# A change to a kernel

A Trainium2 kernel in raw Bass. Each change is traced through the code before it is run; then its result is given, and at the end why.

## The inputs

From the reference program:

~~~python
D_MODEL = 2048
BATCH = 1
SEQ = 512
DEPTH = 1
DN_HEADS = 8
DN_HEAD_DIM = 128
DN_WIDTH = DN_HEADS * DN_HEAD_DIM
CONV_WIDTH = 4
CHUNK = 64
DA_HEADS = 4
DA_HEAD_DIM = 128
DA_V_DIM = 2 * DA_HEAD_DIM
DA_QK_WIDTH = DA_HEADS * 2 * DA_HEAD_DIM
DA_WIDTH = DA_HEADS * DA_V_DIM
Q_BLOCK = 128
D_MIX = DN_WIDTH + DA_WIDTH
OFF_DN_QKV = 0
OFF_DN_Z = OFF_DN_QKV + 3 * DN_WIDTH
OFF_DN_B = OFF_DN_Z + DN_WIDTH
OFF_DN_A = OFF_DN_B + DN_HEADS
OFF_DA_Q = OFF_DN_A + DN_HEADS
OFF_DA_K = OFF_DA_Q + DA_QK_WIDTH
OFF_DA_V = OFF_DA_K + DA_QK_WIDTH
D_IN = OFF_DA_V + DA_WIDTH
D_FF = (((8 * D_MODEL + 2) // 3 + 255) // 256) * 256
EPS = 1e-6
kernel_name = "hymba_gdn_diffattn_alibi_swiglu"
_drawn_inputs = setup_inputs
def setup_inputs(seed: int = 0) -> dict:
    key = jax.random.key(seed)
    ks = jax.random.split(key, 20)
    f32 = jnp.float32
    L = DEPTH
    def nrm(k, shape, scale):
        return jax.random.normal(k, shape, f32) * scale
    dt = jnp.exp(jax.random.uniform(ks[5], (L, DN_HEADS), f32, math.log(1e-3), math.log(1e-1)))
    return {
        "x": nrm(ks[0], (BATCH, SEQ, D_MODEL), 1.0),
        "attn_norm_w": 1.0 + nrm(ks[1], (L, D_MODEL), 0.02),
        "w_in": nrm(ks[2], (L, D_MODEL, D_IN), D_MODEL ** -0.5),
        "conv_w": nrm(ks[3], (L, CONV_WIDTH, 3 * DN_WIDTH), CONV_WIDTH ** -0.5),
        "a_log": jnp.log(jax.random.uniform(ks[4], (L, DN_HEADS), f32, 1.0, 16.0)),
        "dt_bias": dt + jnp.log(-jnp.expm1(-dt)),
        "dn_norm_w": 1.0 + nrm(ks[6], (L, DN_HEAD_DIM), 0.02),
        "lam_q1": nrm(ks[7], (L, DA_HEAD_DIM), 0.1),
        "lam_k1": nrm(ks[8], (L, DA_HEAD_DIM), 0.1),
        "lam_q2": nrm(ks[9], (L, DA_HEAD_DIM), 0.1),
        "lam_k2": nrm(ks[10], (L, DA_HEAD_DIM), 0.1),
        "da_norm_w": 1.0 + nrm(ks[11], (L, DA_V_DIM), 0.02),
        "w_out": nrm(ks[12], (L, D_MIX, D_MODEL), D_MIX ** -0.5),
        "ffn_norm_w": 1.0 + nrm(ks[13], (L, D_MODEL), 0.02),
        "w_gate": nrm(ks[14], (L, D_MODEL, D_FF), D_MODEL ** -0.5),
        "w_up": nrm(ks[15], (L, D_MODEL, D_FF), D_MODEL ** -0.5),
        "w_down": nrm(ks[16], (L, D_FF, D_MODEL), D_FF ** -0.5),
        "final_norm_w": 1.0 + nrm(ks[17], (D_MODEL,), 0.02),
    }
def setup_inputs(seed=0):
    import zlib
    import numpy as np
    out = dict(_drawn_inputs(seed))
    spreads = {}
    factors = {'dn_norm_w': 7.511,
     'lam_k1': 3.54,
     'lam_q2': 3.453,
     'da_norm_w': 5.502,
     'ffn_norm_w': 4.393,
     'final_norm_w': 2.827}
    for name, (base, spread) in spreads.items():
        noise = np.random.default_rng([zlib.crc32(name.encode()), seed]).standard_normal(out[name].shape)
        drawn = base * np.exp(spread * noise) if base else spread * noise
        out[name] = __import__('jax').numpy.asarray(drawn.astype(out[name].dtype))
    for name, factor in factors.items():
        out[name] = (out[name] * factor).astype(out[name].dtype)
    return out
~~~

## The kernel

This version passes the check below. Parts that the changes do not touch are left out, as marked.

~~~python
import math
from contextlib import ExitStack
import concourse.bass as bass
from concourse import mybir
F32 = mybir.dt.float32
F32R = mybir.dt.float32r
ACT = mybir.ActivationFunctionType
ALU = mybir.AluOpType
AX = mybir.AxisListType
P = 128
T = 512
D = 2048
TB = T // P
KT = D // P
DN_HEADS, DA_HEADS = 8, 4
TAPS = 4
# ... lines 17 to 19 left out
OFF_B = OFF_Z + DN_WIDTH
OFF_Q = OFF_B + 2 * DN_HEADS
OFF_K = OFF_Q + DA_HEADS * 2 * P
OFF_V = OFF_K + DA_HEADS * 2 * P
# ... lines 24 to 28 left out
SLOTS = 4
LEAD = 3
CHUNKS = 4
FF_GROUPS = D_FF // (4 * P)
U_HEADS = 1
U_ATT = U_HEADS + 4 * DN_HEADS
U_OUT = U_ATT + 6 * DA_HEADS
# ... lines 36 to 45 left out
DN_DVE = (["k", "q", "columns", "gaps", "gap_end", "decay_mask", "decay_beta", "m", "a",
           "bv", "k_dec", "chunk_decay", "q_dec", "x0"]
          + [s for l in range(1, 6) for s in (f"x{l}", f"y{l}")] + ["y6"]
# ... lines 49 to 55 stand in the diff
AT_DVE = (["bias"] + [s for i in range(8) for s in (f"score{i}", f"max{i}")] + ["rsum", "rsum_lam"]
# ... lines 57 to 60 left out
def after(steps, head, name):
    return head * len(steps) + steps.index(name) + 1 + FIRST[id(steps)]
CONSTS = 3 + 3 * 7 + 2 + DA_HEADS
FIRST = {id(DN_PE): 0, id(DN_ACT): 0, id(DN_DVE): 1, id(DN_POOL): 0, id(AT_PE): 0, id(AT_ACT): 0, id(AT_DVE): 1}
def all_done(steps, heads):
    return heads * len(steps) + FIRST[id(steps)]
def build(nc, x, attn_norm_w, w_in, conv_w, a_log, dt_bias, dn_norm_w, lam_q1, lam_k1, lam_q2, lam_k2,
          da_norm_w, w_out, ffn_norm_w, w_gate, w_up, w_down, final_norm_w, out):
    stack = ExitStack()
    def sb(name, shape, dt=F32, where=stack):
        return where.enter_context(nc.sbuf_tensor(name, shape, dt))
    def sem(name):
        return stack.enter_context(nc.semaphore(name))
    with stack:
        bank = [stack.enter_context(nc.psum_tensor(f"bank{i}", [P, 512], F32)) for i in range(8)]
# ... lines 76 to 78 left out
        h_high = sb("h_high", [P, KT, T], F32R)
        h_low = sb("h_low", [P, KT, T], F32R)
        x1 = sb("x1", [P, TB, D])
        mix = x1[:].rearrange("p t (k n) -> p (t k) n", n=T)
        ident = sb("ident", [P, P])
        ones = sb("ones", [P, P])
        part_sq = sb("part_sq", [P, TB, 4])
        ones_r = sb("ones_r", [P, P], F32R)
        small = sb("small", [P, 64])
        conv_rows = sb("conv_rows", [P, P])
        conv_t = sb("conv_t", [P, TAPS, 3, DN_HEADS])
        dn_w = sb("dn_w", [P, 1])
        da_w = sb("da_w", [P, 2])
        lam_v = sb("lam_v", [P, 4, P])
# ... lines 93 to 103 left out
        dt_col = small[:, 18:19]
        alog_col = small[:, 19:20]
        heads = ExitStack()
        stack.enter_context(heads)
        pre = sb("pre", [P, 6, T], where=heads)
# ... lines 109 to 124 left out
        level_m, mxs = sq, rs[:, 1, :]
        k_tiles = lambda view, a: view[:, a:a + 2, :]
        qk_sq = k_tiles(mix, 8)
        q_dec, k_dec, bv, m_t = (mix[:, k, :] for k in range(10, 14))
# ... lines 129 to 133 left out
        xi, yi = d("xi", [P, T]), d("yi", [P, T])
# ... lines 135 to 138 left out
        attention = ExitStack()
        heads.enter_context(attention)
        a = lambda name, shape: sb(name, shape, where=attention)
        v_tok = a("v_tok", [P, TB, 2 * P])
# ... lines 143 to 148 stand in the diff
        neg_max = a("neg_max", [P, 8])
# ... lines 150 to 155 left out
        w_row = sb("w_row", [P, D], where=norms)
        turning = ExitStack()
        norms.enter_context(turning)
        xn = sb("xn", [P, TB, D], where=turning)
# ... lines 160 to 174 left out
        chunks_done = sem("chunks_done")
        x_landed = [sem(f"x_landed{t}") for t in range(TB)]
        row_landed = sem("row_landed")
        params_landed = sem("params_landed")
        const_step = sem("const_step")
        dve_const = sem("dve_const")
        norm_sq = sem("norm_sq")
        norm_log = sem("norm_log")
# ... lines 183 to 188 stand in the diff
        norm_turned = sem("norm_turned")
        norm_high = sem("norm_high")
        norm_low = sem("norm_low")
        conv_first = sem("conv_first")
        conv_tap = sem("conv_tap")
        pre_ready = sem("pre_ready")
        att_pre_ready = sem("att_pre_ready")
# ... lines 196 to 211 left out
        qk_high_ready = sem("qk_high_ready")
# ... lines 213 to 218 stand in the diff
        gate_ready = sem("gate_ready")
        hid_ready = sem("hid_ready")
        hid_high_ready = sem("hid_high_ready")
        hid_low_ready = sem("hid_low_ready")
        stored = sem("stored")
        by_k = lambda w: w[0].rearrange("(k p) n -> p k n", p=P)
        in_v, gate_v, up_v = by_k(w_in), by_k(w_gate), by_k(w_up)
        out_v, down_v = by_k(w_out), by_k(w_down)
# ... lines 227 to 238 stand in the diff
            return scale * (base + j) + plus + i * (per * scale)
        def last_halves(span, j):
            return isinstance(span[1], int) and count(span, j + LEAD) >= HALVES
        def half_done(eng, span, j):
            eng.wait_ge(chunks_done, count(span, j + 1, CHUNKS))
# ... lines 244 to 247 left out
        S_OUT0 = (2 * U_OUT, 0, 4)
# ... lines 249 to 254 left out
        by_chunk = lambda t: t.rearrange("p (c i) -> p c i", c=TB)
        @block.sync
        def _(sp):
            def load(u, slot, src, blocks=KT):
                if not isinstance(u, int) or u >= 2:
                    sp.wait_ge(w_low_ready, 2 * u - 2)
                sp.dma_start(raw[:, slot, :].rearrange("p (k n) -> p k n", k=blocks), src
                             ).then_inc(raw_landed[slot], 16)
            def columns(view, col):
                return view[:, :, bass.ds(col, P)]
            def load_head(h):
                for j, kind in enumerate("qkvz"):
# ... lines 267 to 273 stand in the diff
                         out_v[:, 8 * half_k + 4 * j:8 * half_k + 4 * j + 4, bass.ds(g * T, T)], 4)
            def load_pair(u, n, fb):
                load(u, U_FF % 2, columns(gate_v, n * (4 * P) + fb * P))
                load(u + 1, 1 - U_FF % 2, columns(up_v, n * (4 * P) + fb * P))
            def load_down(u, n):
                for c in range(4):
                    load(u + c, (U_FF + c) % 2, down_v[:, bass.ds(n * 4, 4), c * T:(c + 1) * T], 4)
            for t in range(TB):
                sp.dma_start(x1[:, t, :], x[0, t * P:(t + 1) * P, :]).then_inc(x_landed[t], 16)
# ... lines 283 to 288 stand in the diff
            with sp.Fori(0, DA_HEADS) as n:
# ... lines 290 to 309 left out
        def _(pool):
# ... lines 311 to 333 left out
                                     pattern=[[-1, T]], channel_multiplier=1))
# ... lines 335 to 340 stand in the diff
                pool.wait_ge(pre_ready, 4 * h + 2)
                if not isinstance(h, int):
# ... lines 343 to 346 left out
            def head_levels(h):
# ... lines 348 to 350 left out
                pool.tensor_tensor(by_chunk(yi[:]), ident[:].rearrange("p (c i) -> p c i", c=1).to_broadcast([P, TB, P]),
                                   by_chunk(level_m[:, 0, :]), ALU.subtract).then_inc(dn_pool, 1)
                for l in range(1, 6):
                    if l >= 3:
                        pool.wait_ge(dn_pe, after(DN_PE, h, f"mx{l - 2}"))
                    if l == 2:
                        pool.wait_ge(dn_pool, after(DN_POOL, h, "y0"))
                    pool.tensor_tensor(by_chunk(level_m[:, l % 2, :]), by_chunk(m_t), mask(l), ALU.mult
                                       ).then_inc(dn_pool, 1)
            squares(0)
            with pool.Fori(1, DN_HEADS) as h:
# ... lines 362 to 367 stand in the diff
            def high(span, j, by_block=False):
                if last_halves(span, j):
                    return
                s = span[0] + j + LEAD
                act.wait_ge(raw_landed[(s // 2) % 2], 16 * (s // 4 + 1) + span[1] * (span[2] * 4))
                if by_block:
                    act.wait_ge(chunks_done, CHUNKS * span[0] + CHUNKS * 3 + (j + LEAD - SLOTS) + 1)
                elif not isinstance(span[1], int) or s >= SLOTS:
                    half_done(act, span, j + LEAD - SLOTS)
                A(w_high[:, s % SLOTS, :], raw[:, (s // 2) % 2, (s % 2) * HALF:(s % 2 + 1) * HALF], ACT.Copy
                  ).then_inc(w_high_ready, 1)
            def rstds(r, i, two):
# ... lines 380 to 385 left out
# ... lines 386 to 394 stand in the diff
            def group_square(to, t, g, added, squared):
                act.wait_ge(out_added, added)
                act.wait_ge(norm_sq, squared)
                A(to[:], x1[:, t, bass.ds(g * T, T)], ACT.Square, accum_out=part_sq[:, t, bass.ds(g, 1)]
                  ).then_inc(norm_sq, 1)
# ... lines 400 to 420 stand in the diff
            act.wait_ge(params_landed, PARAMS)
            A(rate, alog_col, ACT.Exp).then_inc(lam_act, 1)
# ... lines 423 to 457 left out
            def dn(gap, h):
                def pe(name):
                    act.wait_ge(dn_pe, after(DN_PE, h, name))
# ... lines 461 to 464 left out
                if gap == 2:
# ... lines 466 to 468 left out
                    A(q_dec, bank[4][:], ACT.Exp).then_inc(dn_act, 1)
                    A(ends[:, 1, :], ends[:, 0, :], ACT.Exp).then_inc(dn_act, 1)
# ... lines 471 to 478 stand in the diff
                    if gap == 19 + 3 * c:
                        pe(f"vn{c}")
                        A(v_new[:, c % 2, :], bank[6][:, c * P:(c + 1) * P], ACT.Copy).then_inc(dn_act, 1)
# ... lines 482 to 506 left out
            def att_out(n, u):
# ... lines 508 to 529 stand in the diff
                        act.wait_ge(at_dve, after(AT_DVE, n, f"max{i}"))
                        e = ex[:, m, ex_block(qb)]
                        A(e, e, ACT.Exp, bias=neg_max[:, i:i + 1], accum_out=row_sum[:, i:i + 1]).then_inc(at_act, 1)
                for k in range(TB):
                    if gap == 22 + 2 * k:
                        pe(f"p_turn{k}")
                        w = (TB - k) * P
                        A(p_t[:, PT_OFF[k]:PT_OFF[k] + w], bank[2 + k % 2][:, 0:w], ACT.Copy).then_inc(at_act, 1)
                if gap == 31:
# ... lines 539 to 545 stand in the diff
                    A(att_rs[:, 1, :], att_rs[:, 0, :], ACT.Exp, scale=-0.5).then_inc(at_act, 1)
# ... lines 547 to 575 left out
            def att_window(n, before):
                span = S_ATT(n)
                for gap in range(12 * CHUNKS):
# ... lines 579 to 588 left out
                    else:
                        if gap == 0:
                            half_done(act, span, -1)
# ... lines 592 to 610 stand in the diff
                att(gap, DA_HEADS - 1)
# ... lines 612 to 629 left out
            for t in range(TB):
                if t == 3:
                    for j in (1, 2):
                        high(S_OUT1_LAST, j, by_block=True)
                group_square(squares_out, t, 3, 28 + t + 1, TB + 12 + t)
# ... lines 635 to 641 stand in the diff
                A(gate_act[:, fb % 2, :], bank[2 + 2 * (fb % 2)][:], ACT.Silu).then_inc(gate_ready, 1)
# ... lines 643 to 649 stand in the diff
                high(S_FF0, j)
# ... lines 651 to 675 left out
            for t in range(TB):
                for c in (2, 3):
# ... lines 678 to 684 stand in the diff
            V = nc.vector
            def low(span, j):
                if last_halves(span, j):
                    return
                s = span[0] + j + LEAD
                dve.wait_ge(w_high_ready, count(span, j + LEAD + 1))
                V.tensor_tensor(w_low[:, s % SLOTS, :], raw[:, (s // 2) % 2, (s % 2) * HALF:(s % 2 + 1) * HALF],
                                w_high[:, s % SLOTS, :].bitcast(F32), ALU.subtract).then_inc(w_low_ready, 1)
# ... lines 693 to 698 left out
            def times_row(r, t, cols_of):
                V.tensor_tensor(xn[:, t, cols_of], x1[:, t, cols_of], w_row[:, cols_of], ALU.mult).then_inc(norm_scaled, 1)
            def diagonals(r, pair):
                dve.wait_ge(norm_rstd, 2 * r + pair + 1)
                for t in (2 * pair, 2 * pair + 1):
                    V.tensor_scalar(diag[:, t, :], ident[:], rstd[:, t:t + 1], None, ALU.mult).then_inc(norm_diag, 1)
# ... lines 705 to 726 stand in the diff
                V.tensor_tensor(lam_v[:, 2 * i, :], lam_v[:, 2 * i, :], lam_v[:, 2 * i + 1, :], ALU.mult).then_inc(lam_step, 1)
# ... lines 728 to 795 left out
            def dn(gap, h):
                def pe(name):
                    dve.wait_ge(dn_pe, after(DN_PE, h, name))
                def act(name):
                    dve.wait_ge(dn_act, after(DN_ACT, h, name))
# ... lines 801 to 842 left out
                if gap == 5:
                    dve.wait_ge(dn_pool, after(DN_POOL, h, "y0"))
                    V.transpose(xi[:], yi[:]).then_inc(dn_dve, 1)
                for l in range(1, 7):
# ... lines 847 to 860 stand in the diff
                            V.tensor_tensor(to, to, turned, ALU.subtract).then_inc(dn_dve, 1)
                for c in range(TB):
                    at = slice(c * P, (c + 1) * P)
# ... lines 864 to 881 left out
            def att(gap, n):
                def act(name):
                    dve.wait_ge(at_act, after(AT_ACT, n, name))
                def own(name):
# ... lines 886 to 892 stand in the diff
                        dve.wait_ge(at_pe, after(AT_PE, n, f"score{i}"))
# ... lines 894 to 906 left out
                for q in range(TB):
                    if gap == 18 + q // 2:
                        V.tensor_scalar(ex[:, 1, ex_block(q)], ex[:, 1, ex_block(q)], inv_sum[:, 4 + q:5 + q], None,
                                        ALU.mult).then_inc(at_dve, 1)
                        own(f"p_low{q}")
# ... lines 912 to 918 stand in the diff
                            to = att_o[:, e, :]
                        else:
                            to = mix[:, bass.ds(2 * n + DN_HEADS + e, 1), :].rearrange("p a n -> p (a n)")
# ... lines 922 to 963 left out
            def mix_split(k):
                dve.wait_ge(mix_high, k // 2 + 1)
                V.tensor_tensor(h_low[:, k:k + 2, :], mix[:, k:k + 2, :], h_high[:, k:k + 2, :].bitcast(F32),
                                ALU.subtract).then_inc(mix_low, 1)
# ... lines 968 to 1001 left out
            for t in range(TB):
# ... lines 1003 to 1007 left out
                if t % 2 == 1:
# ... lines 1009 to 1015 stand in the diff
                                ).then_inc(hid_ready, 1)
            def hidden_low(n, fb):
# ... lines 1018 to 1070 left out
        def _(pe):
            M = nc.tensor.matmul
            def turn(out_ap, in_ap, n=P):
                return nc.tensor.transpose(out_ap, in_ap, ident[0:n, 0:n])
            def three(out_ap, stat, mov, start, stop):
                M(out_ap, stat[0], mov[0], start=start, stop=False, skip_group_check=True)
                M(out_ap, stat[0], mov[1], start=False, stop=False, skip_group_check=True)
                return M(out_ap, stat[1], mov[0], start=False, stop=stop, skip_group_check=True)
            def weights(slot, at):
                return w_high[:, slot, at], w_low[:, slot, at]
            def half_ready(span, j):
                pe.wait_ge(w_low_ready, count(span, j + 1))
            def column_chunk(span, j, c, b, part):
                slot = (span[0] + j) % SLOTS
                if c == 0:
                    half_ready(span, j)
                for kk in (2 * c, 2 * c + 1):
                    k = 8 * part + kk
# ... lines 1089 to 1094 stand in the diff
                    half_ready(span, j)
                for kk in range(2):
                    last = three(bank[OUT_BANKS[t] if b is None else b][:], tuple(a[:, k0 + kk, t * P:(t + 1) * P] for a in acts),
                                 weights(slot, slice(kk * T, (kk + 1) * T)), start and kk == 0, stop and kk == 1)
                last.then_inc(chunks_done, 1)
            pe.wait_ge(const_step, CONSTS)
# ... lines 1101 to 1107 stand in the diff
                        if r == 1 and t == 1 and g == 0:
                            pe.wait_ge(out_added, 32)
                        if t >= 2:
                            pe.wait_ge(norm_low, 16 * r + 4 * (t - 2) + g + 1)
                        for k in range(4):
                            at = slice((4 * g + k) * P, (4 * g + k + 1) * P)
# ... lines 1114 to 1122 stand in the diff
                for i, rows in enumerate((gates, betas)):
                    for c in range(TB):
                        last = turn(bank[2][:, (4 * i + c) * 16:(4 * i + c + 1) * 16], rows[:, c * P:(c + 1) * P], 16)
# ... lines 1126 to 1134 left out
            def dn(gap, h):
                def act(name):
                    pe.wait_ge(dn_act, after(DN_ACT, h, name))
# ... lines 1138 to 1141 left out
                def chunks(b, stat, mov):
                    for c in range(TB):
# ... lines 1144 to 1149 stand in the diff
                    last.then_inc(dn_pe, 1)
# ... lines 1151 to 1172 left out
                for l in range(1, 7):
                    if gap == 5 + 2 * l:
                        if l < 6:
                            pool(f"level{l}")
                        if l == 1:
# ... lines 1178 to 1185 stand in the diff
                        act(f"mx{l}")
                        if l == 1:
# ... lines 1188 to 1197 stand in the diff
                    at = slice(c * P, (c + 1) * P)
# ... lines 1199 to 1215 left out
            def att(gap, n):
                def act(name):
# ... lines 1218 to 1237 stand in the diff
                          start=True, stop=True).then_inc(at_pe, 1)
# ... lines 1239 to 1248 left out
                if gap in (30, 31):
                    e = gap - 30
                    act("p3")
                    for k in range(TB):
                        w = (TB - k) * P
# ... lines 1254 to 1263 stand in the diff
                    pe.wait_ge(conv_tap, 9 * h)
# ... lines 1265 to 1292 left out
            def att_window(n, before):
# ... lines 1294 to 1309 stand in the diff
                    else:
                        att(gap, before)
            att_window(0, None)
# ... lines 1313 to 1330 stand in the diff
                    for t in range(TB):
# ... lines 1332 to 1334 left out
            for t in range(TB):
# ... lines 1336 to 1352 stand in the diff
                        row_chunk(span, j0 + j, t, (hid_high, hid_low), 2 * (j % 2), j % 2 == 0, j % 2 == 1)
            for fb in range(4):
# ... lines 1355 to 1384 left out
~~~

## The check

Each version is built for the chip and then run in the instruction-level simulator with its race detector on. The run must end, and the outputs must be finite and agree with the reference within bounds. A version can fail by a data race, a semaphore race, a deadlock, NaN or inf, wrong values, a read of memory that it has not written, or a refusal by the build. The simulator fills memory that was never written with NaN and refuses most reads of bytes that still belong to an earlier tile.

## Change 1, to the kernel above

~~~diff
--- before.py
+++ after.py
@@ -49,7 +49,7 @@
           + ["s0"] + [s for c in (1, 2) for s in (f"r{c}", f"s{c}")] + ["r3", "o_scaled", "o"])
 DN_POOL = ["level0", "y0"] + [f"level{l}" for l in range(1, 6)]
 SC = [(m, qb) for m in range(2) for qb in range(TB)]
-AT_PE = (["v_turn0", "v_turn1"] + [f"score{i}" for i in range(8)] + [f"p_turn{k}" for k in range(TB)]
+AT_PE = ([f"score{i}" for i in range(8)] + [f"p_turn{k}" for k in range(TB)]
          + ["pv0", "pv1", "squares"])
 AT_ACT = (["v0", "v1"] + [f"exp{i}" for i in range(8)] + [f"p{k}" for k in range(TB)]
           + ["square0", "square1", "log", "rstd"])
@@ -143,6 +143,8 @@
         ex = a("ex", [P, 2, EXP_WIDTH])
         p_t = a("p_t", [P, EXP_WIDTH])
         bias_h = a("bias_h", [P, T])
+        att_sum_high = sb("att_sum_high", [P, T], F32R, where=attention)
+        att_sum_low = sb("att_sum_low", [P, T], F32R, where=attention)
         att_sq = a("att_sq", [P, 2, T])
         att_rs = a("att_rs", [P, 2, T])
         att_o = a("att_o", [P, 2, T])
@@ -183,6 +185,7 @@
         norm_rstd = sem("norm_rstd")
         norm_sum = sem("norm_sum")
         norm_scaled = sem("norm_scaled")
+        norm_scaled2 = sem("norm_scaled2")
         norm_diag = sem("norm_diag")
         out_scaled_act = sem("out_scaled_act")
         out_scaled = sem("out_scaled")
@@ -213,6 +216,9 @@
         qk_low_ready = sem("qk_low_ready")
         dn_pe, dn_act, dn_dve, dn_pool = sem("dn_pe"), sem("dn_act"), sem("dn_dve"), sem("dn_pool")
         at_pe, at_act, at_dve = sem("at_pe"), sem("at_act"), sem("at_dve")
+        att_summed = sem("att_summed")
+        att_sum_high_ready = sem("att_sum_high_ready")
+        att_sum_low_ready = sem("att_sum_low_ready")
         mix_high = sem("mix_high")
         mix_low = sem("mix_low")
         out_added = sem("out_added")
@@ -227,12 +233,13 @@
         def in_column(kind, head):
             return {"q": 0, "k": DN_WIDTH, "v": 2 * DN_WIDTH, "z": OFF_Z}[kind] + head * P
         def att_column(u, head):
-            return (OFF_V, OFF_V + P, OFF_Q, OFF_K, OFF_Q + P, OFF_K + P)[u] + head * 2 * P
-        OUT_BANKS = (0, 1, 6, 7)
+            return (None, None, OFF_Q, OFF_K, OFF_Q + P, OFF_K + P)[u] + head * 2 * P
+        OUT_BANKS = (1, 7, 6, 0)
+        ATT_BANKS = (1, 7, 0, 7, 1, 0)
         PAIR = (slice(0, 2), slice(2, 4))
         ADDED_END = 32 + 16 * (FF_GROUPS - 1)
         END_BANKS = (OUT_BANKS[0:2], OUT_BANKS[2:4])
-        NORM_BANKS = ((2, 3, 4, 5), OUT_BANKS)
+        NORM_BANKS = ((2, 3, 4, 5), (0, 1, 6, 7))
         block = stack.enter_context(nc.Block())
         def count(span, j, scale=1, plus=0):
             base, i, per = span
@@ -267,7 +274,11 @@
                     load(4 * h + U_HEADS + j, (U_HEADS + j) % 2, columns(in_v, in_column(kind, h)))
             def load_attention(n):
                 for j in range(6):
-                    load(6 * n + U_ATT + j, (U_ATT + j) % 2, columns(in_v, att_column(j, n)))
+                    if j < 2:
+                        load(6 * n + U_ATT + j, (U_ATT + j) % 2,
+                             in_v[:, 8 * j:8 * j + 8, bass.ds(OFF_V + n * (2 * P), 2 * P)], KT // 2)
+                    else:
+                        load(6 * n + U_ATT + j, (U_ATT + j) % 2, columns(in_v, att_column(j, n)))
             def load_out(g, half_k):
                 for j in range(2):
                     load(2 * g + U_OUT + 8 * half_k + j, (U_OUT + j) % 2,
@@ -283,6 +294,16 @@
                 if t == 1:
                     sp.dma_start(w_row[:], attn_norm_w[0:1, :].to_broadcast([P, D])).then_inc(row_landed, 16)
             load(0, 0, columns(in_v, OFF_B))
+            sp.wait_ge(dve_const, 2)
+            sp.dma_start(conv_rows[0:TAPS * 24, :], conv_w[0].rearrange("t (b c) -> (t b) c", c=P)).then_inc(params_landed, 16)
+            sp.dma_start(dn_w[:], dn_norm_w[0].rearrange("(c a) -> c a", a=1)).then_inc(params_landed, 16)
+            for e in range(2):
+                sp.dma_start(da_w[:, e:e + 1], da_norm_w[0, e * P:(e + 1) * P].rearrange("(c a) -> c a", a=1)
+                              ).then_inc(params_landed, 16)
+            for i, v in enumerate((lam_q1, lam_k1, lam_q2, lam_k2)):
+                sp.dma_start(lam_v[:, i, :], v[0:1, :].to_broadcast([P, P])).then_inc(params_landed, 16)
+            sp.dma_start(dt_col[8:16, :], dt_bias[0].rearrange("(c a) -> c a", a=1)).then_inc(params_landed, 16)
+            sp.dma_start(alog_col[8:16, :], a_log[0].rearrange("(c a) -> c a", a=1)).then_inc(params_landed, 16)
             load_head(0)
             with sp.Fori(1, DN_HEADS) as h:
                 load_head(h)
@@ -335,6 +356,9 @@
             for n in range(DA_HEADS):
                 const(pool.memset(slopes[:, n:n + 1], 2.0 ** (-8.0 * (n + 1) / DA_HEADS)))
             assert steps[0] == CONSTS
+            pool.wait_ge(x_landed[2], 16)
+            pool.wait_ge(row_landed, 16)
+            pool.tensor_tensor(xn[:, 2, :], x1[:, 2, :], w_row[:], ALU.mult).then_inc(norm_scaled2, 1)
             def mask(l):
                 return levels[:, l:l + 1, :].to_broadcast([P, TB, P])
             def squares(h):
@@ -362,6 +386,12 @@
                 head_levels(h - 1)
                 squares(h)
             head_levels(DN_HEADS - 1)
+            with pool.Fori(0, DA_HEADS) as n:
+                pool.wait_ge(at_act, after(AT_ACT, n, "square1"))
+                pool.tensor_tensor(att_sq[:, 0, :], att_sq[:, 0, :], att_sq[:, 1, :], ALU.add).then_inc(att_summed, 1)
+                pool.wait_ge(att_sum_high_ready, n + 1)
+                pool.tensor_tensor(att_sum_low[:], att_sq[:, 0, :], att_sum_high[:].bitcast(F32), ALU.subtract
+                                   ).then_inc(att_sum_low_ready, 1)
         @block.scalar
         def _(act):
             A = nc.scalar.activation
@@ -386,9 +416,8 @@
                 A(rstd_log[:, two], sum_sq[:, two], ACT.Ln, scale=1.0 / D, bias=EPS).then_inc(norm_log, 1)
                 act.wait_ge(norm_log, 2 * r + i + 1)
                 A(rstd[:, two], rstd_log[:, two], ACT.Exp, scale=-0.5).then_inc(norm_rstd, 1)
-            def high_parts(r):
-                for t in range(TB):
-                    for g in range(4):
+            def high_parts(r, t, groups=range(4)):
+                for g in groups:
                         act.wait_ge(norm_turned, 16 * r + 4 * t + g + 1)
                         A(h_high[:, 4 * g:4 * g + 4, t * P:(t + 1) * P],
                           bank[NORM_BANKS[t % 2][g]][:].rearrange("p (k i) -> p k i", k=4), ACT.Copy).then_inc(norm_high, 1)
@@ -400,21 +429,18 @@
             act.wait_ge(dve_const, 2)
             for pair in range(2):
                 for t in (2 * pair, 2 * pair + 1):
+                    if t == 3:
+                        high_parts(0, 0, range(2))
                     act.wait_ge(x_landed[t], 16)
                     A(h_low[:, 4 * t:4 * t + 4, :].rearrange("p k n -> p (k n)"), x1[:, t, :], ACT.Square,
                       accum_out=sum_sq[:, t:t + 1]).then_inc(norm_sq, 1)
                 rstds(0, pair, PAIR[pair])
-            act.dma_start(conv_rows[0:TAPS * 24, :], conv_w[0].rearrange("t (b c) -> (t b) c", c=P)).then_inc(params_landed, 16)
-            act.dma_start(dn_w[:], dn_norm_w[0].rearrange("(c a) -> c a", a=1)).then_inc(params_landed, 16)
-            for e in range(2):
-                act.dma_start(da_w[:, e:e + 1], da_norm_w[0, e * P:(e + 1) * P].rearrange("(c a) -> c a", a=1)
-                              ).then_inc(params_landed, 16)
-            for i, v in enumerate((lam_q1, lam_k1, lam_q2, lam_k2)):
-                act.dma_start(lam_v[:, i, :], v[0:1, :].to_broadcast([P, P])).then_inc(params_landed, 16)
-            act.dma_start(dt_col[8:16, :], dt_bias[0].rearrange("(c a) -> c a", a=1)).then_inc(params_landed, 16)
-            act.dma_start(alog_col[8:16, :], a_log[0].rearrange("(c a) -> c a", a=1)).then_inc(params_landed, 16)
-            high_parts(0)
-            for j in range(-LEAD, 0):
+            high_parts(0, 0, range(2, 4))
+            high_parts(0, 1)
+            high((0, 0, 4), -LEAD)
+            high_parts(0, 2)
+            high_parts(0, 3)
+            for j in range(1 - LEAD, 0):
                 high((0, 0, 4), j)
             act.wait_ge(lam_step, 4)
             A(lam_exp, lam_dot, ACT.Exp).then_inc(lam_act, 1)
@@ -471,8 +497,11 @@
                 for l in range(1, 7):
                     if gap == 5 + 2 * l:
                         pe(f"mx{l}")
-                        if l < 6:
+                        if l < 5:
                             A(mxs, bank[3][:], ACT.Copy).then_inc(dn_act, 1)
+                        elif l == 5:
+                            A(mxs[32:64, 0:T // 2], bank[3][0:32, 0:T // 2], ACT.Copy)
+                            A(mxs[96:P, 0:T // 2], bank[3][32:64, 0:T // 2], ACT.Copy).then_inc(dn_act, 1)
                         else:
                             A(mxs[64:P, 0:T // 2], bank[3][0:64, 0:T // 2], ACT.Copy).then_inc(dn_act, 1)
                 for c in range(TB):
@@ -508,22 +537,26 @@
                 if u == 5:
                     pass
                 elif not isinstance(n, int) or n > 0:
-                    reader = ("v_turn0", "v_turn1", "score3", "score3", "score7")[u]
-                    act.wait_ge(at_pe, after(AT_PE, n - 1, reader))
+                    if u < 2:
+                        act.wait_ge(at_act, after(AT_ACT, n - 1, f"v{u}"))
+                    else:
+                        act.wait_ge(at_pe, after(AT_PE, n - 1, ("score3", "score3", "score7")[u - 2]))
                 elif u < 2:
                     act.wait_ge(dn_dve, after(DN_DVE, DN_HEADS - 1, "q"))
                 elif u == 2:
                     act.wait_ge(dn_pe, after(DN_PE, DN_HEADS - 1, "v_turn"))
                 elif u == 3:
                     act.wait_ge(dn_dve, all_done(DN_DVE, DN_HEADS))
-                A(pre[:, u, :], bank[(U_ATT + u) % 2][:], ACT.Copy).then_inc(att_pre_ready, 1)
+                A(pre[:, u, :], bank[ATT_BANKS[u]][:], ACT.Copy).then_inc(att_pre_ready, 1)
             def att(gap, n):
                 def pe(name):
                     act.wait_ge(at_pe, after(AT_PE, n, name))
                 if gap == 0:
+                    act.wait_ge(at_dve, all_done(AT_DVE, n))
+                    act.wait_ge(dn_dve, all_done(DN_DVE, DN_HEADS))
+                    act.wait_ge(att_pre_ready, 6 * n + 2)
                     for e in range(2):
-                        pe(f"v_turn{e}")
-                        A(v_tok[:, :, e * P:(e + 1) * P], bank[2 + e][:].rearrange("p (b c) -> p b c", b=TB), ACT.Copy
+                        A(v_tok[:, 2 * e:2 * e + 2, :].rearrange("p b c -> p (b c)"), pre[:, e, :], ACT.Copy
                           ).then_inc(at_act, 1)
                 for i, (m, qb) in enumerate(SC):
                     if gap == 2 + 2 * i:
@@ -539,7 +572,10 @@
                     for e in range(2):
                         pe(f"pv{e}")
                         A(att_sq[:, e, :], bank[4 + e][:], ACT.Square).then_inc(at_act, 1)
-                if gap == 33:
+                if gap == 32:
+                    act.wait_ge(att_summed, n + 1)
+                    A(att_sum_high[:], att_sq[:, 0, :], ACT.Copy).then_inc(att_sum_high_ready, 1)
+                if gap == 34:
                     pe("squares")
                     A(att_rs[:, 0, :], bank[2][:], ACT.Ln, scale=1.0 / (2 * P), bias=EPS).then_inc(at_act, 1)
                     act.wait_ge(at_act, after(AT_ACT, n, "log"))
@@ -592,19 +628,20 @@
                             att_out(before, 5)
                         att(gap, before)
                     for u in range(5):
-                        if gap == 8 * (u + 1) + 1:
-                            half_done(act, span, 2 * u + 1)
+                        if gap == max(8 * (u + 1), 16) + 1:
+                            half_done(act, span, max(2 * u + 1, 3))
                             att_out(n, u)
             att_window(0, None)
             with act.Fori(1, DA_HEADS) as n:
                 att_window(n, n - 1)
+            def mix_split(k):
+                A(h_high[:, k:k + 2, :], mix[:, k:k + 2, :], ACT.Copy).then_inc(mix_high, 1)
+            half_done(act, S_OUT0, -2)
+            act.wait_ge(at_dve, all_done(AT_DVE, DA_HEADS - 1))
+            mix_split(0)
+            mix_split(2)
             half_done(act, S_OUT0, -1)
             att_out(DA_HEADS - 1, 5)
-            act.wait_ge(at_dve, all_done(AT_DVE, DA_HEADS - 1))
-            def mix_split(k):
-                A(h_high[:, k:k + 2, :], mix[:, k:k + 2, :], ACT.Copy).then_inc(mix_high, 1)
-            mix_split(0)
-            mix_split(2)
             for gap in range(16 * CHUNKS):
                 if gap % CHUNKS == 0:
                     high(S_OUT0, gap // CHUNKS)
@@ -635,7 +672,8 @@
                 if t % 2 == 1:
                     rstds(1, t // 2, PAIR[t // 2])
             high(S_OUT1_LAST, 3, by_block=True)
-            high_parts(1)
+            for t in range(TB):
+                high_parts(1, t)
             def gate_out(n, fb):
                 if not isinstance(n, int) or 4 * n + fb >= 2:
                     act.wait_ge(hid_ready, 4 * n + fb - 1)
@@ -643,7 +681,7 @@
             def hidden_high(n, fb):
                 act.wait_ge(hid_ready, 4 * n + fb + 1)
                 A(hid_high[:, fb, :], hidden[:, fb % 2, :], ACT.Copy).then_inc(hid_high_ready, 1)
-            act.wait_ge(norm_scaled, TB + 16)
+            act.wait_ge(norm_scaled, TB - 1 + 16)
             act.dma_start(w_row[:], final_norm_w.rearrange("(a n) -> a n", a=1).to_broadcast([P, D])
                           ).then_inc(row_landed, 16)
             for j in range(16):
@@ -678,7 +716,7 @@
                     group_square(last_squares, t, c, ADDED_END + 8 + 2 * t + c - 1, TB + 16 + 8 + 2 * t + c - 2)
                 rstds(2, t, slice(t, t + 1))
                 act.wait_ge(norm_rstd, 4 + t + 1)
-                act.wait_ge(norm_scaled, TB + 16 + 8)
+                act.wait_ge(norm_scaled, TB - 1 + 16 + 8)
                 A(x1[:, t, 0:D // 2], x1[:, t, 0:D // 2], ACT.Copy, scale=rstd[:, t:t + 1]).then_inc(out_scaled_act, 1)
         @block.vector
         def _(dve):
@@ -705,22 +743,27 @@
             def sums(two, n):
                 dve.wait_ge(norm_sq, n)
                 V.tensor_reduce(sum_sq[:, two], part_sq[:, two, :], AX.X, ALU.add).then_inc(norm_sum, 1)
-            def low_parts(r):
-                for t in range(TB):
-                    for g in range(4):
+            def low_parts(r, t, groups=range(4)):
+                for g in groups:
                         dve.wait_ge(norm_high, 16 * r + 4 * t + g + 1)
                         at = (slice(None), slice(4 * g, 4 * g + 4), slice(t * P, (t + 1) * P))
                         V.tensor_tensor(h_low[at], bank[NORM_BANKS[t % 2][g]][:].rearrange("p (k i) -> p k i", k=4),
                                         h_high[at].bitcast(F32), ALU.subtract).then_inc(norm_low, 1)
             dve.wait_ge(row_landed, 16)
             dve.wait_ge(const_step, 2)
-            for pair in range(2):
-                for t in (2 * pair, 2 * pair + 1):
-                    dve.wait_ge(x_landed[t], 16)
-                    times_row(0, t, slice(0, D))
-                diagonals(0, pair)
-            low_parts(0)
-            for j in range(-LEAD, 0):
+            for t in (0, 1, 3):
+                dve.wait_ge(x_landed[t], 16)
+                times_row(0, t, slice(0, D))
+                if t == 0:
+                    diagonals(0, 0)
+            low_parts(0, 0, range(2))
+            diagonals(0, 1)
+            low_parts(0, 0, range(2, 4))
+            low_parts(0, 1)
+            low((0, 0, 4), -LEAD)
+            low_parts(0, 2)
+            low_parts(0, 3)
+            for j in range(1 - LEAD, 0):
                 low((0, 0, 4), j)
             dve.wait_ge(params_landed, PARAMS)
             for i in range(2):
@@ -847,14 +890,23 @@
                     if gap == 6 + 2 * l:
                         if l < 6:
                             pe(f"xmx{l}")
-                            V.tensor_tensor(xi[:], xi[:], bank[4][:], ALU.subtract).then_inc(dn_dve, 1)
+                            if l < 5:
+                                to, joined = xi[:], bank[4][:]
+                            else:
+                                to = by_chunk(xi[32:64, :])[:, :, 0:32]
+                                joined = by_chunk(bank[4][0:32, 0:P])
+                            V.tensor_tensor(to, to, joined, ALU.subtract).then_inc(dn_dve, 1)
                         if l < 5:
                             own(f"x{l}")
                             V.transpose(yi[:], xi[:]).then_inc(dn_dve, 1)
                         else:
                             pe(f"xmx_turn{l}")
                             if l == 5:
-                                to, turned = yi[:], bank[5][:]
+                                for i in range(2):
+                                    to = by_chunk(yi[64 * i:64 * i + 32, :])[:, :, 64 * i + 32:64 * i + 64]
+                                    turned = by_chunk(bank[5][32 * i:32 * i + 32, 0:T // 2])[:, :, 32 * i:32 * i + 32]
+                                    if i == 0:
+                                        V.tensor_tensor(to, to, turned, ALU.subtract)
                             else:
                                 to = by_chunk(yi[0:64, :])[:, :, 64:P]
                                 turned = by_chunk(bank[5][0:64, 0:T // 2])
@@ -886,7 +938,6 @@
                     dve.wait_ge(at_dve, after(AT_DVE, n, name))
                 if gap == 0:
                     dve.wait_ge(const_step, CONSTS)
-                    dve.wait_ge(at_pe, after(AT_PE, n, "v_turn1"))
                     V.tensor_scalar(bias_h[:], base_bias[:], slopes[:, bass.ds(n, 1)], None, ALU.mult).then_inc(at_dve, 1)
                 for i, (m, qb) in enumerate(SC):
                     if gap == 1 + 2 * i:
@@ -912,7 +963,7 @@
                         V.scalar_tensor_tensor(out=ex[:, 0, ex_block(q)], in0=ex[:, 0, ex_block(q)],
                                                scalar=inv_sum[:, q:q + 1], in1=ex[:, 1, ex_block(q)],
                                                op0=ALU.mult, op1=ALU.subtract).then_inc(at_dve, 1)
-                if gap == 33:
+                if gap == 34:
                     act("rstd")
                     for e in range(2):
                         if isinstance(n, int):
@@ -1009,7 +1060,8 @@
                     sums(PAIR[t // 2], TB + 12 + t + 1)
                     diagonals(1, t // 2)
             low(S_OUT1_LAST, 3)
-            low_parts(1)
+            for t in range(TB):
+                low_parts(1, t)
             def product(n, fb):
                 dve.wait_ge(gate_ready, 4 * n + fb + 1)
                 V.tensor_tensor(hidden[:, fb % 2, :], gate_act[:, fb % 2, :], bank[3 + 2 * (fb % 2)][:], ALU.mult
@@ -1089,6 +1141,16 @@
                     last = three(bank[b][:], weights(slot, slice(kk * P, (kk + 1) * P)), (h_high[:, k, :], h_low[:, k, :]),
                                  k == 0, k == KT - 1)
                 last.then_inc(chunks_done, 1)
+            def value_chunk(span, j, c):
+                slot = (span[0] + j) % SLOTS
+                if c == 0:
+                    half_ready(span, j)
+                k = CHUNKS * j + c
+                for t in range(TB):
+                    at = slice(t % 2 * 2 * P, (t % 2 + 1) * 2 * P)
+                    last = three(bank[ATT_BANKS[t // 2]][:, at], tuple(h[:, k, t * P:(t + 1) * P] for h in (h_high, h_low)),
+                                 weights(slot, slice(c * 2 * P, (c + 1) * 2 * P)), k == 0, k == KT - 1)
+                last.then_inc(chunks_done, 1)
             def row_chunk(span, j, t, acts, k0, start, stop, b=None):
                 slot = (span[0] + j) % SLOTS
                 if t == 0:
@@ -1101,7 +1163,10 @@
             pe.wait_ge(dve_const, 3)
             def norm(r, scaled):
                 for t in range(TB):
-                    pe.wait_ge(norm_scaled, scaled + t + 1)
+                    if r == 0 and t == 2:
+                        pe.wait_ge(norm_scaled2, 1)
+                    else:
+                        pe.wait_ge(norm_scaled, scaled + t + (0 if r == 0 and t == 3 else 1))
                     pe.wait_ge(norm_diag, TB * r + t + 1)
                     for g in range(4):
                         b = NORM_BANKS[t % 2][g]
@@ -1114,9 +1179,12 @@
                             last = M(bank[b][:, k * P:(k + 1) * P], xn[:, t, at], diag[:, t, :], start=True, stop=True)
                         last.then_inc(norm_turned, 1)
             norm(0, 0)
-            pe.wait_ge(norm_low, 16)
+            def turned_ready(r, j, c):
+                if c % 2 == 0:
+                    pe.wait_ge(norm_low, 16 * r + 12 + 2 * j + c // 2 + 1)
             for j in range(2):
                 for c in range(CHUNKS):
+                    turned_ready(0, j, c)
                     column_chunk((0, 0, 4), j, c, 0, j)
             def gates_turned():
                 pe.wait_ge(ba_dve, 6)
@@ -1144,6 +1212,10 @@
                         at = slice(c * P, (c + 1) * P)
                         last = M(bank[b][:, at], stat[:, at], mov[:, at], start=True, stop=True)
                     last.then_inc(dn_pe, 1)
+                def even32(view, c):
+                    return view[:, c * P:(c + 1) * P].rearrange("p (g b s) -> p g b s", b=2, s=32)[:, :, 0, :]
+                def odd32(view, c):
+                    return view[:, c * P:(c + 1) * P].rearrange("p (g b s) -> p g b s", b=2, s=32)[:, :, 1, :]
                 def halves(b, stat, mov):
                     for c in range(TB):
                         last = M(bank[b][0:64, c * 64:(c + 1) * 64], stat(c), mov(c), start=True, stop=True)
@@ -1178,8 +1250,10 @@
                             dve("x0")
                         else:
                             dve(f"x{l - 1}")
-                        if l < 6:
+                        if l < 5:
                             chunks(3, level_m[:, l % 2, :], xi[:])
+                        elif l == 5:
+                            halves(3, lambda c: odd32(level_m[:, 1, :], c), lambda c: even32(xi, c))
                         else:
                             halves(3, lambda c: m_t[:, c * P + 64:(c + 1) * P], lambda c: xi[:, c * P:c * P + 64])
                     if gap == 6 + 2 * l:
@@ -1188,10 +1262,14 @@
                             dve("k_dec")
                         else:
                             dve(f"y{l - 1}")
-                        if l < 6:
+                        if l < 5:
                             chunks(4, yi[:], mxs)
                         if l == 5:
-                            chunks(5, mxs, yi[:])
+                            for c in range(TB):
+                                last = M(bank[4][0:32, c * 32:(c + 1) * 32], yi[:, c * P + 32:c * P + 64],
+                                         mxs[:, c * 64:c * 64 + 32], start=True, stop=True)
+                            last.then_inc(dn_pe, 1)
+                            halves(5, lambda c: mxs[:, c * 64:(c + 1) * 64], lambda c: odd32(yi, c))
                         if l == 6:
                             halves(5, lambda c: mxs[:, c * 64:(c + 1) * 64], lambda c: yi[:, c * P + 64:(c + 1) * P])
                 for c in range(TB):
@@ -1218,20 +1296,13 @@
                     pe.wait_ge(at_act, after(AT_ACT, n, name))
                 def dve(name):
                     pe.wait_ge(at_dve, after(AT_DVE, n, name))
-                if gap == 0:
+                if gap == 1:
                     pe.wait_ge(at_dve, all_done(AT_DVE, n))
                     pe.wait_ge(dn_dve, all_done(DN_DVE, DN_HEADS))
-                    pe.wait_ge(att_pre_ready, 6 * n + 2)
-                    for e in range(2):
-                        for k in range(TB):
-                            last = turn(bank[2 + e][:, k * P:(k + 1) * P], pre[:, e, k * P:(k + 1) * P])
-                        last.then_inc(at_pe, 1)
                 for i, (m, qb) in enumerate(SC):
                     if gap == 1 + 2 * i:
                         pe.wait_ge(att_pre_ready, 6 * n + (4 if m == 0 else 6))
-                        if i < 2:
-                            act(f"v{i}")
-                        else:
+                        if i >= 2:
                             dve(f"score{i - 2}")
                         w = (qb + 1) * P
                         M(bank[2 + i % 2][:, 0:w], pre[:, 2 + 2 * m, qb * P:(qb + 1) * P], pre[:, 3 + 2 * m, 0:w],
@@ -1254,10 +1325,10 @@
                         last = M(bank[4 + e][:, k * P:T], v_tok[:, k, e * P:(e + 1) * P], p_t[:, PT_OFF[k]:PT_OFF[k] + w],
                                  start=(k == 0), stop=(k == TB - 1), skip_group_check=True)
                     last.then_inc(at_pe, 1)
-                if gap == 33:
-                    act("square1")
-                    M(bank[2][:], ones[:], att_sq[:, 0, :], start=True, stop=False)
-                    M(bank[2][:], ones[:], att_sq[:, 1, :], start=False, stop=True).then_inc(at_pe, 1)
+                if gap == 34:
+                    pe.wait_ge(att_sum_low_ready, n + 1)
+                    M(bank[2][:], ones_r[:], att_sum_high[:], start=True, stop=False)
+                    M(bank[2][:], ones_r[:], att_sum_low[:], start=False, stop=True).then_inc(at_pe, 1)
             def head_unit_ready(h, j):
                 first = isinstance(h, int)
                 if j == 0 and not first:
@@ -1294,16 +1365,22 @@
                 span = S_ATT(n)
                 for gap in range(12 * CHUNKS):
                     j, c = divmod(gap, CHUNKS)
-                    if gap % 8 == 0:
-                        u = gap // 8
-                        if before is None and u < 2:
-                            if u == 0:
-                                pe.wait_ge(conv_tap, 9 * DN_HEADS)
-                            else:
-                                pe.wait_ge(pre_ready, 4 * DN_HEADS)
+                    if gap == 0:
+                        if before is None:
+                            pe.wait_ge(conv_tap, 9 * DN_HEADS)
                         else:
-                            pe.wait_ge(att_pre_ready, 6 * n + u - 1)
-                    column_chunk(span, j, c, (U_ATT + j // 2) % 2, j % 2)
+                            pe.wait_ge(att_pre_ready, 6 * n - 1)
+                    if gap == 16:
+                        if before is None:
+                            pe.wait_ge(pre_ready, 4 * DN_HEADS)
+                        else:
+                            pe.wait_ge(att_pre_ready, 6 * n)
+                    if gap in (24, 32, 40):
+                        pe.wait_ge(att_pre_ready, 6 * n + gap // 8 - 1)
+                    if gap < 16:
+                        value_chunk(span, j, c)
+                    else:
+                        column_chunk(span, j, c, ATT_BANKS[j // 2], j % 2)
                     if before is None:
                         if gap < 32:
                             dn(gap, DN_HEADS - 1)
@@ -1313,18 +1390,18 @@
             with pe.Fori(1, DA_HEADS) as n:
                 att_window(n, n - 1)
             h_parts = (h_high, h_low)
-            pe.wait_ge(att_pre_ready, 6 * DA_HEADS)
             for gap in range(16 * CHUNKS):
                 j, t = divmod(gap, CHUNKS)
+                if gap < 2:
+                    pe.wait_ge(att_pre_ready, 6 * DA_HEADS - 1)
+                if gap == 3:
+                    pe.wait_ge(att_pre_ready, 6 * DA_HEADS)
                 if j < 4 and t == 0:
                     pe.wait_ge(mix_low, j + 1)
                 if j % 4 == 0 and j > 0:
                     pe.wait_ge(out_added, j - 4 + t + 1)
-                if gap == 0:
-                    att(gap, DA_HEADS - 1)
                 row_chunk(S_OUT0, j, t, h_parts, 2 * (j % 4), j % 4 == 0, j % 4 == 3)
-                if gap > 0:
-                    att(gap, DA_HEADS - 1)
+                att(gap, DA_HEADS - 1)
             pe.wait_ge(mix_low, 9)
             with pe.Fori(0, 3) as g:
                 for j in range(4):
@@ -1336,17 +1413,19 @@
                 pe.wait_ge(out_added, 24 + t + 1)
                 for j in range(4):
                     row_chunk(S_OUT1_LAST, j, t, h_parts, 8 + 2 * j, j == 0, j == 3)
-            norm(1, TB + 12)
-            pe.wait_ge(norm_low, 32)
+            norm(1, TB - 1 + 12)
             def pair(span, j0, n, fb):
                 if not isinstance(n, int) or 4 * n + fb >= 2:
                     pe.wait_ge(hid_ready, 4 * n + fb - 1)
                 for j in range(4):
                     for c in range(CHUNKS):
+                        if isinstance(n, int) and 4 * n + fb == 0 and j < 2:
+                            turned_ready(1, j, c)
                         column_chunk(span, j0 + j, c, 2 + 2 * (fb % 2) + j // 2, j % 2)
             def down(span, j0, n, added, halves=8):
-                pe.wait_ge(hid_low_ready, 4 * n + 4)
                 for j in range(halves):
+                    if j < 2:
+                        pe.wait_ge(hid_low_ready, 4 * n + 2 * j + 2)
                     for t in range(TB):
                         if j % 2 == 0:
                             pe.wait_ge(out_added, added + 4 * (j // 2) - 4 + t + 1)
~~~

### Trace

1. Hunks in diff order.
   - AT_PE loses `v_turn0/1`.
   - New SBUF `att_sum_high/low` ([P,512] F32R, 2 KiB per partition each); new semaphores `norm_scaled2`, `att_summed`, `att_sum_high_ready`, `att_sum_low_ready`.
   - `att_column` drops V; OUT_BANKS becomes (1,7,6,0); ATT_BANKS is (1,7,0,7,1,0); NORM_BANKS is spelled out.
   - SP loads V weights as two units of 8 k-blocks × 256 columns, and the parameter DMAs move from ACT to SP.
   - Pool scales token block 2 and gains a loop that sums `att_sq`.
   - ACT and DVE split `high_parts`/`low_parts` per t and group.
   - Level 5 of the DN inversion shrinks to 32-blocks (banks 3, 4, 5, `mxs`, `xi`, `yi`).
   - ACT copies V straight into `v_tok`; waits and gaps of `att_out` change; `mix_split` moves before the last `att_out`.
   - Waits on `norm_scaled` drop by one.
   - PE gains `value_chunk`, `turned_ready`, new bank waits and finer waits in `down`.

2. Norm counts. DVE runs `times_row` for t in (0,1,3), giving `norm_scaled` 1, 2, 3; PE asks 1 at t=0, 2 at t=1, `norm_scaled2` 1 at t=2 and 0+3+0 = 3 at t=3. Later uses say TB-1, which matches. Can the interleaving lock? ACT's `high_parts(0, 0, range(2))` before the t=3 Square needs `norm_turned` 2, which needs block 0 scaled and `norm_diag` 1; DVE issues those before waiting on `norm_high`. DVE's `diagonals(0, 1)` needs `norm_rstd` 2, which ACT reaches without needing DVE's low parts. No cycle appears.

3. Square scratch in `h_low`: Square t fills k 4t..4t+3. Could early low parts collide with it? DVE writes k 0..7 after `norm_high`, whose ACT instructions follow rstds pair 0, which waited for Squares 0 and 1. Groups 2 and 3 (k 8..15) come after `diagonals(0, 1)`, hence after Squares 2 and 3. Ordered.

4. `turned_ready`: the chunk (j,c) reads k = 8j+2c, +1, group 2j + c//2; the wait is 16r+12+group+1, which is that group's low part for t=3, with earlier t already past. For j=1, c=2: 16 at r=0. Correct.

5. Level 5 algebra. The level-5 `halves` puts odd blocks g=0,1 on output partitions 0:32 and 32:64; ACT moves them to 32:64 and 96:128 of `mxs`. Partitions 0:32 and 64:96 still hold level 4 data: does that leak? Before level 5 `yi` is block diagonal in 32s, so its odd columns are zero on those rows; stale finite values times zero give zero. `xi[32:64, 0:32]` gets the g=0 join, the only one that level 6 needs from `xi[:, c*P:c*P+64]`. `yi` gets both joins, at (0:32, 32:64) and (64:96, 96:128). Bank 5 rows 32i, columns 32i match. The first of each pair of ACT and DVE writes has no increment; the Trainium skill's PSUM page calls those queues strict FIFO, and the second write carries the increment. The values come out right.

6. Attention sum. Pool adds after `square1`, ACT makes the F32R high after `att_summed` n+1, Pool the low after `att_sum_high_ready` n+1, PE multiplies after `att_sum_low_ready` n+1. Next-head overwrites follow through PE `squares` and `rstd`. All Pool operands are in SBUF. Ordered.

7. V weight layout. A unit is 8×256 = 2048 columns, a half is 4 k-blocks; `k = CHUNKS * j + c` runs 0 (j=0,c=0), 7 (j=1,c=3), 15 (j=3,c=3), and `slice(c * 2 * P, (c + 1) * 2 * P)` addresses it. Correct. `v_tok[:, 2e:2e+2, :]` takes bank e's two token blocks, matching t//2.

8. Bank reuse. At n ≥ 1, gap 0 waits 6n-1, so u=4 (bank 1) and u=3 (bank 7) of n-1 are evacuated; gap 16 waits 6n for bank 0; gap 40 waits 6n+4, past u=2. For n=0 the value chunks enter bank 7 while `dn` of the last head runs; which banks every `dn` step uses is in left-out lines, so this stays open.

9. Accumulation inside `value_chunk`. The lines are `at = slice(t % 2 * 2 * P, (t % 2 + 1) * 2 * P)` and `three(bank[ATT_BANKS[t // 2]][:, at], ..., k == 0, k == KT - 1)`. So t=0 uses bank 1 columns 0:256, t=1 bank 1 columns 256:512, t=2 and t=3 the same halves of bank 7. Both halves stay open over k = 0..15. Does one half's start disturb the other?
   - j=0,c=0,k=0,t=0: the first matmul has start=True, clears bank 1's bits and writes 0:256; the other two add. Bits of 0:256 are set.
   - k=0,t=1: start=True again in bank 1. The Trainium skill's PSUM page states that a first-matmul flag clears the whole 2 KiB bank on the written quadrants, whichever columns it writes. All 128 partitions are written, so bits of 0:256 become clear; 256:512 are set. Data stays.
   - k=1,t=0: start=False into 0:256 with clear bits: the first matmul of `three` overwrites, and the k=0 product is gone. The next two add.
   - k=1,t=1: bits set, adds normally.
   - k=2..15: both halves add. At k=15 no further clear occurs.
   Bank 7 behaves the same for t=2 and t=3.

10. Effect of step 9. Token blocks 0 and 2 of V, in all four attention heads, lack model columns 0:128 of 2048. That is 1/16 of the variance, a relative error near 25% on half the V rows, and finite. The head norm rescales but does not restore direction. `skip_group_check=True` in `three` passes over the group check, and the PSUM page says no error is raised.

11. Remaining places. The tail: bank 1 and 7 wait 6·4-1 = 23, bank 0 at gap 3 waits 24, which ACT posts after `half_done(act, S_OUT0, -1)`, needing no tail chunk. `down` waits 4n+2 then 4n+4, matching two hidden blocks per half. The `even32` operands are [P,2,32] against a 2-D output of 64 columns; the element counts agree, but the builder's view of the shapes is not printed. The 4 KiB growth cannot be totalled.

12. Weighing: synchronisation that is printed closes. The possible faults (bank 7 against `dn`, operand shapes) rest on unseen lines. Step 9 happens on every schedule, since PE order is fixed, and it gives finite but wrong attention values. The forecast is a mismatch with the reference.

Verdict before the run: it gives wrong values (chance of passing: 12 in 100).

### Result

The version was refused by the build.

~~~text
AssertionError: matmul: the stationary operand (lhsT) lowers to [[1024, 128], [64, 2], [1, 32]], which must be a [K, M] pattern with exactly one free dimension (got 3 dims including the partition dim); slice or rearrange lhsT so its free dims merge (the compiler back end: "RHS AP can only have one free dimension")
  line 1363, in _: head_window(h, h - 1)
  line 1358, in head_window: dn(gap, before)
  line 1256, in dn: halves(3, lambda c: odd32(level_m[:, 1, :], c), lambda c: even32(xi, c))
  line 1221, in halves: last = M(bank[b][0:64, c * 64:(c + 1) * 64], stat(c), mov(c), start=True, stop=True)
~~~

## Trying a fix

Step 11 left the operand shapes open; the message settles them. At level 5, `odd32(level_m[:, 1, :], c)` picks columns 32:64 and 96:128 of a 128-column chunk. It lowers to [64, 2], [1, 32] beside the partition pair [1024, 128]: two free dims, where lhsT may have one. The added line `halves(3, ...)` sets this off. The repair must supply a single run; all 128 columns do, giving rows 32:64 and 96:128 of bank 3 the joins that ACT needs, so its two copies must read there. The other `odd32` and `even32` uses are moving operands, which this message does not refuse. Behind it stands step 9's fault: `k == 0` starts two groups per bank. Only the first may start.

~~~diff
--- before.py
+++ after.py
@@ -501,6 +501,6 @@
                             A(mxs, bank[3][:], ACT.Copy).then_inc(dn_act, 1)
                         elif l == 5:
-                            A(mxs[32:64, 0:T // 2], bank[3][0:32, 0:T // 2], ACT.Copy)
-                            A(mxs[96:P, 0:T // 2], bank[3][32:64, 0:T // 2], ACT.Copy).then_inc(dn_act, 1)
+                            A(mxs[32:64, 0:T // 2], bank[3][32:64, 0:T // 2], ACT.Copy)
+                            A(mxs[96:P, 0:T // 2], bank[3][96:P, 0:T // 2], ACT.Copy).then_inc(dn_act, 1)
                         else:
                             A(mxs[64:P, 0:T // 2], bank[3][0:64, 0:T // 2], ACT.Copy).then_inc(dn_act, 1)
@@ -1150,5 +1150,5 @@
                     at = slice(t % 2 * 2 * P, (t % 2 + 1) * 2 * P)
                     last = three(bank[ATT_BANKS[t // 2]][:, at], tuple(h[:, k, t * P:(t + 1) * P] for h in (h_high, h_low)),
-                                 weights(slot, slice(c * 2 * P, (c + 1) * 2 * P)), k == 0, k == KT - 1)
+                                 weights(slot, slice(c * 2 * P, (c + 1) * 2 * P)), k == 0 and t % 2 == 0, k == KT - 1)
                 last.then_inc(chunks_done, 1)
             def row_chunk(span, j, t, acts, k0, start, stop, b=None):
@@ -1254,5 +1254,8 @@
                             chunks(3, level_m[:, l % 2, :], xi[:])
                         elif l == 5:
-                            halves(3, lambda c: odd32(level_m[:, 1, :], c), lambda c: even32(xi, c))
+                            for c in range(TB):
+                                last = M(bank[3][:, c * 64:(c + 1) * 64], level_m[:, 1, c * P:(c + 1) * P],
+                                         even32(xi, c), start=True, stop=True)
+                            last.then_inc(dn_pe, 1)
                         else:
                             halves(3, lambda c: m_t[:, c * P + 64:(c + 1) * P], lambda c: xi[:, c * P:c * P + 64])
~~~

The stationary operand becomes one run of 128 columns, and one increment still ends the step, so `dn_pe` counts stay. In `value_chunk` the start at t=0 or t=2 clears the bank's bits, the other half's first product overwrites, and both halves then add. Open risks are the [P,2,32] moving operands against 64 output columns, bank 7 against the last head's `dn`, and the SBUF total, none of which the refused build reached. A pass is somewhat likelier than not. Chance of passing: 62 in 100.

The patched version passed the check.

The pass shows that the build takes the one-run operand and the [P,2,32] moving operand; nothing was run on a chip. For the check the patch cures the fault, giving up the 64-column stationary width in the bank 3 product of level 5; one matmul per 32-column run is another way. The `value_chunk` hunk was not tested alone. The forecast's "none of which the refused build reached" is false for SBUF: `build` allocates its tensors before any matmul. The refusal did not settle all the operand shapes, as the try said: it settled the stationary one, and the `even32` shape that step 11 left open was settled only by this pass. The run also reported no race over bank 7, but the `dn` lines that would show why are left out.

## Why change 1 failed

The rule comes from the message: a stationary operand must be a [K, M] pattern whose free dimensions merge into one. Before the change level 5 went through `chunks(3, level_m[:, l % 2, :], xi[:])`, whose slices are runs of 128 columns. For the second fault the rule is step 9's: of two groups open at once on the same quadrants of one bank, only the first matmul issued there may start. Before the change each V unit had a whole bank.

On a chip. The build refuses this version, so no program exists and nothing reaches a chip.

The trace in hindsight. Step 5 fell short. Its algebra stands, but it checked partitions, columns and stale data of level 5 and not the shape of the stationary operand. Step 11 came near: it named `even32`, the moving operand, which the patched version keeps and the build accepts. Step 12 was imprecise where it said that the possible fault in operand shapes rests on unseen lines: `odd32` and its use as `stat(c)` are both printed, and only the builder's rule is not. Every other stationary slice printed for `halves` is one contiguous run, such as `m_t[:, c * P + 64:(c + 1) * P]`.

Steps 9 and 10 found a second fault that the PSUM page supports, and the patched version removes it with `k == 0 and t % 2 == 0`. Its wrong values were never run, since the build failed first, so the forecast of a mismatch in step 12 and the verdict named the wrong outcome.

To carry over. When a change feeds a matmul a strided or regrouped view as its stationary operand, write out the [step, count] pairs and check that the free dimensions merge into one; equal element counts are not enough.
